# A change to a kernel

A Trainium2 kernel in raw Bass for eight cores. Each change is traced through the code before it is run; then its result is given, and at the end why.

## The inputs

From the reference program:

~~~python
D_MODEL = 2048
BATCH = 8
SEQ = 2048
DEPTH = 1
HEAD_DIM = 128
N_HEADS_SB = 8
N_HEADS_FOX = 8
D_SB = N_HEADS_SB * HEAD_DIM
D_FOX = N_HEADS_FOX * HEAD_DIM
D_FF = -(-8 * D_MODEL // (3 * 256)) * 256
Q_BLOCK = 128
RMS_EPS = 1e-6
SPLIT_SIZES = (D_SB, D_SB, D_SB, D_FOX, D_FOX, D_FOX, N_HEADS_FOX, D_MODEL, D_MODEL)
SPLIT_POINTS = (D_SB, 2 * D_SB, 3 * D_SB,
                3 * D_SB + D_FOX, 3 * D_SB + 2 * D_FOX, 3 * D_SB + 3 * D_FOX,
                3 * D_SB + 3 * D_FOX + N_HEADS_FOX,
                3 * D_SB + 3 * D_FOX + N_HEADS_FOX + D_MODEL)
D_IN = 3 * D_SB + 3 * D_FOX + N_HEADS_FOX + 2 * D_MODEL
kernel_name = "hybrid_stickbreak_forgetting_gated_block"
def setup_inputs(seed: int = 0) -> dict:
    key = jax.random.key(seed)
    ks = jax.random.split(key, 14)
    f32 = jnp.float32
    def dense(k, fan_in, fan_out):
        return jax.random.normal(k, (DEPTH, fan_in, fan_out), f32) * (fan_in ** -0.5)
    def gain(k):
        return 1.0 + 0.02 * jax.random.normal(k, (DEPTH, D_MODEL), f32)
    return {
        "x": jax.random.normal(ks[0], (BATCH, SEQ, D_MODEL), f32),
        "norm_mix_pre": gain(ks[1]),
        "norm_mix_post": gain(ks[2]),
        "w_in": dense(ks[3], D_MODEL, D_IN),
        "b_forget": 3.0 + 0.1 * jax.random.normal(ks[4], (DEPTH, N_HEADS_FOX), f32),
        "w_branch_sb": dense(ks[5], D_SB, D_MODEL),
        "w_branch_fox": dense(ks[6], D_FOX, D_MODEL),
        "w_out": dense(ks[7], D_MODEL, D_MODEL),
        "norm_ffn_pre": gain(ks[8]),
        "norm_ffn_post": gain(ks[9]),
        "w_ffn_gate": dense(ks[10], D_MODEL, D_FF),
        "w_ffn_up": dense(ks[11], D_MODEL, D_FF),
        "w_ffn_down": dense(ks[12], D_FF, D_MODEL),
    }
~~~

## The kernel

This version passes the check below. Parts that the changes do not touch are left out, as marked.

~~~python
import numpy as np
import ml_dtypes
from contextlib import ExitStack
import concourse.bass as bass
import concourse.mybir as mybir
from concourse.bass_utils import run_bass_kernel_spmd
F32 = mybir.dt.float32
BF16 = mybir.dt.bfloat16
U8 = mybir.dt.uint8
AF = mybir.ActivationFunctionType
ALU = mybir.AluOpType
AX = mybir.AxisListType
D = 2048
S = 2048
NH = 8
HX = 2 * NH
DFF = 5632
KC = D // 128
FC = DFF // 128
NB = S // 128
TH = 1024
TB = TH // 128
EPS = 1e-6
SCALE = 128 ** -0.5
COL_F = 6144
COL_GSB = 6152
BASE = 16512
ARENA = 212736
M = 118.125
LAG = 6500
NXS = 5
NST = 5
M5, M4, M3, M1, M2, M7, M6 = range(7)
NM = FC
NQ = 7 * NM
LEAD = 8
GSEQ = [(0, 0), (0, 1), (1, 0), (1, 1), (2, 0), (2, 1)]
FRONT = {1: "K0 F0 K1 F1", 2: "Q0 Q1 K2 F2 Q2", 3: "V0 V1 V2 K3 F3 Q3"}
def front_order():
    out = [FRONT.get(i, "").split() for i in range(4)]
    todo = ["V3"] + [f"{n}{i}" for i in range(4, NB) for n in "KFQV"]
    for i in range(4, NB):
        m = todo.index(f"V{i}") + 1 - min(i - 3, 4) if i < NB - 1 else len(todo)
        out.append(todo[:m])
        del todo[:m]
    return [[(it[0], int(it[1:])) for it in its] for its in out]
def attention_pieces():
    out = []
    for hx in range(HX):
        for i in range(NB - 1, -1, -1):
            n = 128 * (i + 1)
            if n > 1024:
                out.append((hx, i, 1024, n, False))
            out.append((hx, i, 0, min(n, 1024), True))
    return out
class Plan:
    def __init__(self):
        P = self.pieces = attention_pieces()
# ... lines 59 to 62 left out
        self.before = {}
# ... lines 64 to 74 left out
        def retire(step, lim, banks=None):
            for it in list(waiting):
                if it[1] < lim and (banks is None or self.bank[it[0]] in banks):
                    waiting.remove(it)
                    self.copies[step].append(it[0])
                    self.ev_count[it[0]] = len(self.ev_count) + 1
        def take(key, b, step):
            assert all(self.bank[w[0]] != b for w in waiting), key
            self.bank[key] = b
            self.before[key] = held.get(b)
            held[b] = key
        def product(step, it):
# ... lines 87 to 99 left out
        def value(step, q):
            nonlocal no_, npv
            hx, c, b0 = q
            key = (hx, "o", c)
            if b0 == 0:
                take(key, 6 + no_ % 2, step)
                no_ += 1
            self.tensor[step].append((hx, "o", c, b0))
            if b0 + 8 >= 4 * c + 4:
                npv += 1
                self.pv_count[hx, c] = npv
                waiting.append((key, step))
# ... lines 112 to 184 left out
    def queue(pvq, clock, hx, i):
        c, r = divmod(i, 4)
        if r == 0:
            for b0 in range(0, 4 * c + 4, 8):
                pvq.append((clock + LAG, (hx, c, b0)))
    def late_rows(self, g):
        P = self.pieces
        if g == self.steps:
            return [(HX - 1, 0)]
        hx, i, a, b, last = P[g]
        if i == NB - 1:
            return [(hx - 1, 0)] if not last and hx > NH else []
        return [(hx, i + 1)] if last else []
    @staticmethod
    def gates():
        return [(HX, "g", gi, tc, a) for gi in range(len(GSEQ)) for tc in range(2) for a in range(2)]
    def fill(self, hx):
        if hx == HX - 1:
            return [(HX, "n", 0)] * 4 + self.gates()[:-8]
        its = [(hx + 1, kind, t, a) for kind in "kqv" for t in range(4) for a in range(2)]
        if hx == 0:
            its[16:16] = [(1, "c", 3)]
            its[12:12] = [(1, "c", 2)]
            its[8:8] = [(1, "c", 1)]
        return its
def build_nc():
    nc = bass.Bass("TRN2", target_bir_lowering=False)
    wqkv_t = nc.dram_tensor("wqkv_t", [48, 128, KC, 128], F32, kind="ExternalInput").ap()
    wf_t = nc.dram_tensor("wf_t", [128, KC, 8], F32, kind="ExternalInput").ap()
    wg_t = nc.dram_tensor("wg_t", [32, 128, KC, 128], F32, kind="ExternalInput").ap()
    wb_t = nc.dram_tensor("wb_t", [KC, 128, 2 * NH, 128], F32, kind="ExternalInput").ap()
    wo_t = nc.dram_tensor("wo_t", [16, 128, 4, 512], F32, kind="ExternalInput").ap()
    wfg_t = nc.dram_tensor("wfg_t", [FC, 128, KC, 128], F32, kind="ExternalInput").ap()
    wfu_t = nc.dram_tensor("wfu_t", [FC, 128, KC, 128], F32, kind="ExternalInput").ap()
    wfd_t = nc.dram_tensor("wfd_t", [44, 128, 4, 512], F32, kind="ExternalInput").ap()
    bf_d = nc.dram_tensor("bfg", [128, 128], F32, kind="ExternalInput").ap()
    cbf_d = nc.dram_tensor("cbf", [128, 3 * 128], BF16, kind="ExternalInput").ap()
    cf_d = nc.dram_tensor("cf32", [128, 4 * 128 + 1], F32, kind="ExternalInput").ap()
    xn = nc.dram_tensor("x", [S, D], F32, kind="ExternalInput").ap()
    grow = nc.dram_tensor("grow", [4, 128, D], F32, kind="ExternalInput").ap()
    out = nc.dram_tensor("out", [S, D], F32, kind="ExternalOutput").ap()
    OTs = nc.dram_tensor("OTs", [HX, 128, S], BF16).ap()
    Ls = nc.dram_tensor("Ls", [NH, NB, 128], F32).ap()
    mixs = nc.dram_tensor("mixs", [S, D], F32).ap()
    hs = nc.dram_tensor("hs", [S, D], F32).ap()
    u2s = nc.dram_tensor("u2s", [S, D], BF16).ap()
    ffs = nc.dram_tensor("ffs", [S, D], F32).ap()
    with ExitStack() as top:
        top.enter_context(nc.sbuf_tensor("arena", [128, ARENA], U8))
        def at(name, kb, shape, dtype):
            return nc.alloc_sbuf_tensor_at(name, shape, dtype, offset=BASE + int(kb * 1024))
        def sem(name):
            return top.enter_context(nc.semaphore(name))
        def sems(name, n):
            return [sem(f"{name}{i}") for i in range(n)]
# ... lines 240 to 265 left out
        V = [at("V0", 203.75, [128, NB, 128], BF16), at("V1", M + 10, [128, NB, 128], BF16)]
        Ost = [at(f"Ost{i}", M + i, [128, 512], BF16) for i in range(2)]
        WT = [at("WT0", 38.125, [128, 12, 512], BF16), at("WT1", M + 14, [128, 16, 512], BF16)]
# ... lines 269 to 276 left out
        OT = [at(f"OT{i}", M + k, [128, TH], BF16) for i, k in enumerate(
# ... lines 278 to 297 left out
        YS = {M1: E1[:, :, :], M5: Y22, M4: E2[:, :, :], M6: Y12, M7: Y21, M3: E4[:, :, :], M2: Y11}
# ... lines 299 to 309 left out
        for i in range(4):
            t = top.enter_context(nc.psum_tensor(f"ps{i}", [128, 1024], F32))
# ... lines 312 to 315 left out
        P = plan.pieces
        NP = plan.steps
        NSB = NP // 2
        front = front_order()
        def flat(t):
            return t[:, :, :].rearrange("p a b -> p (a b)")
        def uTs(k, a, b):
            return uTh[a // TH][:, k, a % TH:a % TH + b - a]
        items = [wqkv_t[hh // NH * 24 + j * 8 + hh % NH] for hh in range(HX) for j in (1, 0, 2)]
        items += [wg_t[c + j * KC] for c, j in GSEQ] + [wb_t[0], wb_t[1]]
        NA = len(items)
        for hf in range(2):
# ... lines 328 to 331 left out
        LAST = [len(items) - 1, len(items) + 43]
        for hf in range(2):
            items += [wfd_t[i] for i in range(44)]
        NW = len(items)
        NL = NW - 11
        JF = [LAST[0] + 1, LAST[1] + 1]
        def bf_tile(j):
            if j >= NL:
                return wl[j - NL]
            return ring[j % 4] if j < NA else ring[ring_n(j)]
        def ring_n(j):
            if j < JF[0]:
                return (j - NA + 4) % 6
            hf = int(j >= JF[1])
            return (ring_n(LAST[hf] - 5) + 4 + j - JF[hf]) % 6
        def stage(j):
            if j < 3:
                return (wst[0], wst[1], wsx)[j]
            return wst[(j - 3) % 2] if j < NA else wst[stage_n(j)]
        def stage_n(j):
            if j < JF[0]:
                return (j - NA + 2) % 3
            hf = int(j >= JF[1])
            return (stage_n(LAST[hf] - 2) + j - JF[hf]) % 3
        casts, loads = {}, {}
        for first, end in ((NA, JF[0]), (JF[0], JF[1]), (JF[1], NW)):
# ... lines 358 to 381 left out
        def block_slot(hf, m, x):
            a, b = block_home[m, x]
            return (stage_n(LAST[hf] - 2) + a) % 3, b
        block_count, half_loads = {}, {}
        for hf in range(2):
            for m, x in block_order:
                k = block_slot(hf, m, x)
                half_loads[k] = half_loads.get(k, 0) + 1
                block_count[hf, m, x] = 16 * half_loads[k]
        def comb_tile(hf, q):
            return comb[(2 * ring_n(LAST[hf] - 5) + q) % 12]
        s_cbf, s_cf, s_g1, s_bfg, s_wf = (sem(n) for n in ("cbf_in", "cf_in", "g1_in", "bfg_in", "wf_in"))
        s_x = sems("x_in", NXS)
# ... lines 395 to 418 left out
        s_half = [sems(f"w_half{i}_", 2) for i in range(3)]
        s_pd, s_es, s_cd, s_ca = (sem(n) for n in ("prod_mm", "ysum_done", "comb_dve", "comb_act"))
        s_ac, s_dv = sem("ff_act"), sem("ff_dve")
        s_fi, s_fh, s_fd, s_fo = (sem(n) for n in ("fb_in", "fhb_in", "fin_done", "fin_out"))
# ... lines 423 to 426 left out
        def x_count(i):
            return 16 * (i // NXS + 1)
        def w_load(e, j, s, n):
            e.dma_start(out=flat(stage(j)), in_=items[j].rearrange("p a b -> p (a b)")).then_inc(s, n)
        def w_arrived(e, j):
            if j < 3:
                e.wait_ge(s_w0[j], 16)
            elif j < 6:
                e.wait_ge(s_w0[(j - 3) % 2], 16 * ((j - 3) // 2 + 2))
            elif j < NA:
                e.wait_ge(s_wa[(j - 3) % 2], 16 * ((j - 4) // 2))
            elif j < NA + 2:
                e.wait_ge(s_wb[j - NA], 16)
            else:
                e.wait_ge(s_wc[stage_n(j)], arrived[j])
        def cast_count(j):
            return j - 2
        def w_ready(e, j):
            e.wait_ge(s_cast, cast_count(j))
        def copied(e, key):
            e.wait_ge(s_ev, plan.ev_count[key])
        def rows_turned(e, hx, i):
            row = plan.turned[hx, i]
            e.wait_ge(s_wt[row % 4], 16 * (row // 4 + 1))
        def gate_n(hf, c, j, tc):
            return 64 * hf + 4 * c + 2 * j + tc + 1
        def branch_n(hf, c, j, tc):
            if hf == 0 and c < 2:
                return 4 * j + 2 * c + tc + 1
            return 64 * hf + 4 * c + 2 * j + tc + 1
        def stored(e, s, n=32):
            for k in range(NST):
                e.wait_ge(s_st[s][k], 16 * len(range(k, n, NST)))
# ... lines 460 to 474 left out
        TURNS = (1, 3, 5, 7, 9, 11, 12, 13)
        def used_by(its):
            return [it for it in its if it[1] in "kqvg" and it[-1] == 0 and (it[1] == "g" and it[3] == 0 or it[1] != "g" and it[2] == 0)]
        def w_index(it):
            if it[1] == "g":
                return 3 * HX + it[2]
            return 3 * it[0] + "kqv".index(it[1])
        def mix_order(hf):
            out_ = []
            for c in range(0 if hf else 3, KC + 2):
                if c < KC:
                    out_ += [("gate", c, 0), ("gate", c, 1)]
                if c >= (2 if hf else 4):
                    out_.append(("branch", c - 2, None))
            return out_
        used_at = {}
        for (hx, kind, *q), n in plan.pj_count.items():
            if kind in "kqv" and q[0] == 3:
                used_at[3 * hx + "kqv".index(kind)] = (s_pj, n)
            elif kind == "g" and q[1] == 1:
                used_at[3 * HX + q[0]] = (s_pj, n)
# ... lines 496 to 498 left out
        for hf in range(2):
# ... lines 500 to 507 left out
        for hf in range(2):
# ... lines 509 to 513 left out
        def w_freed(e, j):
            e.wait_ge(*used_at[j])
        def tensor_front(e):
            for i in range(NB):
# ... lines 518 to 529 left out
                for kind, b in front[i]:
# ... lines 531 to 533 left out
                    if kind == "F":
# ... lines 535 to 541 left out
                        continue
                    n = "KQV".index(kind)
                    if b == 0:
                        e.wait_ge(s_cast0, n + 1)
# ... lines 546 to 557 left out
        def tensor_bank_free(e, key):
            if plan.before[key] is not None:
                copied(e, plan.before[key])
            elif plan.bank[key] < 2:
                e.wait_ge((s_fk, s_fv)[plan.bank[key]], 4)
            else:
                e.wait_ge(s_ua, NB)
                e.wait_ge(s_ud, NB)
# ... lines 566 to 699 left out
                            ins = e.matmul(out=bt, lhsT=w[:, k, :], rhs=uTs(k, t0, t0 + 512),
                                           start=(k == 0), stop=(k == KC - 1))
                        ins.then_inc(s_gt, 1)
                jw += 1
            return jw
        def tensor_out(e, s, jw, ng, nchunks=4):
            hf = s % 2
            for n in range(nchunks):
                for g in range(ng):
                    w = flat(bf_tile(jw))
                    w_ready(e, jw)
                    if n == 0 and s < 2:
                        e.wait_ge(s_mg, 32 * hf + 8 * g + 8)
                    if n == 0 and s >= 2:
                        e.wait_ge(s_dv, dve_n(hf, 2 * g + 1, V_A22))
                    for tb in range(TB):
                        if g == 0:
                            if n:
                                e.wait_ge(s_oq, 32 * s + 8 * (n - 1) + tb + 1)
                            elif s < 2:
                                if tb == 0:
                                    e.wait_ge(s_sg, 64 * hf + 64)
                                elif tb == 4:
                                    e.wait_ge(s_br, 64 * hf + 64)
                            else:
                                e.wait_ge(s_dv, dve_n(hf, NM // 2 - 1, (V_CG, V_CG, V_WG, V_WG, V_A11, V_CU, V_WU, V_A21)[tb]))
                                if tb == 0:
                                    e.wait_ge(s_ac, act_n(hf, NM // 2 - 1, A_G11))
                        for k in range(4):
                            lhs = Mg[g][:, k, tb * 128:(tb + 1) * 128] if s < 2 else aT[:, 4 * g + k, tb * 128:(tb + 1) * 128]
                            ins = e.matmul(out=banks[tb], lhsT=lhs, rhs=w[:, k * 512:(k + 1) * 512],
                                           start=(g == 0 and k == 0), stop=(g == ng - 1 and k == 3))
                        if g == ng - 1:
                            ins.then_inc(s_op, 1)
                    if g < ng - 1:
                        ins.then_inc(s_used, 1)
                    jw += 1
            return jw
        A_S5G, A_G12, A_CPG, A_XG, A_G21, A_G11, A_S5U, A_G22, A_CPU, A_XU = range(10)
        V_DG, V_WG, V_CG, V_DU, V_A12, V_WU, V_A21, V_A11, V_CU, V_A22 = range(10)
        def act_n(hf, p, what):
            return 10 * (NM // 2 * hf + p) + what + 1
        def dve_n(hf, p, what):
            return 10 * (NM // 2 * hf + p) + what + 1
        def comb_made(e, hf, q):
            m, t = divmod(q, 7)
            n = NM * hf + m
            if t in (M4, M3):
                e.wait_ge(s_ca, 2 * n + (t == M4) + 1)
            else:
                e.wait_ge(s_cd, 5 * n + (M5, M1, M2, M7, M6).index(t) + 1)
        def comb_free(e, hf, q):
            if q < 12:
                w_freed(e, LAST[hf] - 5 + q // 2)
            else:
                e.wait_ge(s_pd, NQ * hf + q - 12 + 1)
        def block_in(e, hf, m, x):
            a, b = block_slot(hf, m, x)
            e.wait_ge(s_half[a][b], block_count[hf, m, x])
            return half[a][b]
        BANK = {M5: 2, M4: 3, M3: 2, M1: 0, M2: 3, M7: 0, M6: 1}
        def tensor_gateup(e, hf):
            for q in range(NQ):
                m, t = divmod(q, 7)
                p, up = divmod(m, 2)
                bank = 4 * up + BANK[t]
                comb_made(e, hf, q)
                if m == 0 and t in (M4, M3, M1, M7, M6):
                    e.wait_ge(s_es, 5 * hf + {M4: 1, M3: 2, M7: 3, M6: 4, M1: 5}[t])
                if t == M3:
                    e.wait_ge(s_ac, act_n(hf, p, A_S5U if up else A_S5G))
                elif t in (M1, M2):
                    e.wait_ge(s_dv, dve_n(hf, p, V_DU if up else V_DG))
                elif t in (M7, M6):
                    e.wait_ge(s_ac, act_n(hf, p, A_CPU if up else A_CPG))
                elif p == 0:
                    e.wait_ge(s_oq, 32 * (hf + 1) + 24 + bank + 1)
                else:
                    e.wait_ge(s_dv, dve_n(hf, p - 1, V_A21 if up else V_WG))
                w = comb_tile(hf, q)
                for k in range(8):
                    ins = e.matmul(out=banks[bank], lhsT=w[:, k, :], rhs=YS[t][:, k, :],
                                   start=(t in (M5, M4) and k == 0), stop=(k == 7), skip_group_check=True)
                ins.then_inc(s_pd, 1)
        def tensor_last(e, jw):
            for tb in range(TB):
                e.wait_ge(s_oq, 96 + 16 + tb + 1)
                for f in range(FC):
                    if tb == 0 and f % 4 == 0:
                        w_ready(e, jw + f // 4)
                    ins = e.matmul(out=banks[tb], lhsT=aT[:, f, tb * 128:(tb + 1) * 128],
                                   rhs=flat(wl[f // 4])[:, (f % 4) * 512:(f % 4 + 1) * 512],
                                   start=(f == 0), stop=(f == FC - 1))
                ins.then_inc(s_lp, 1)
        def tensor_program(e):
            tensor_front(e)
            tensor_attention(e)
            jw = NA
            for hf in range(2):
                jw = tensor_mix(e, hf, jw)
                jw = tensor_out(e, hf, jw, 4)
            for hf in range(2):
                tensor_gateup(e, hf)
                jw = tensor_out(e, 2 + hf, jw, 11, 4 - hf)
            tensor_last(e, jw)
        def scalar_front_stat(e, i):
            e.wait_ge(s_x[i % NXS], x_count(i))
            e.activation(out=sqj[:, :], in_=xs[i % NXS][:, :], func=AF.Square,
                         accum_out=rs1[:, i:i + 1]).then_inc(s_stat, 1)
            if i == 0:
                e.wait_ge(s_cf, 16)
            e.wait_ge(s_stat, 3 * i + 1)
            e.activation(out=rs1[:, 16 + i:17 + i], in_=rs1[:, i:i + 1], func=AF.Ln, scale=1.0 / D,
                         bias=eps_f).then_inc(s_stat, 1)
            e.wait_ge(s_stat, 3 * i + 2)
            e.activation(out=rs1[:, 32 + i:33 + i], in_=rs1[:, 16 + i:17 + i], func=AF.Exp,
                         scale=-0.5).then_inc(s_stat, 1)
# ... lines 817 to 867 left out
        NP_ROWS = NH * NB
# ... lines 869 to 873 left out
        def scalar_norm(e, hx, i):
            row = plan.turned[hx, i]
            n = 128 * (i + 1)
            rc = mx[:, row % 2 * 8 + 4:row % 2 * 8 + 5]
            e.wait_ge(s_rc, row - NP_ROWS + 1)
            e.activation(out=Wr[row % 4][:, 0:n], in_=Wr[row % 4][:, 0:n], func=AF.Copy, scale=rc).then_inc(s_wn, 1)
# ... lines 880 to 932 left out
        def scalar_hpass(e, hf, which):
            for n in which:
                if n % 2:
                    scalar_hsum(e, hf, n // 2)
                    scalar_hroot(e, hf, n // 2)
        def scalar_hsum(e, hf, tb):
            k = hf * TB + tb
            e.wait_ge(s_h1, k + 1)
            e.activation(out=ub[hf][:, :], in_=hb[hf][:, :], func=AF.Square,
                         accum_out=st1[hf][:, 0:1]).then_inc(s_hq, 1)
        def scalar_hroot(e, hf, tb):
            k = hf * TB + tb
            e.wait_ge(s_hq, k + 1)
            if tb:
                e.wait_ge(s_h2, k)
            e.activation(out=st1[hf][:, 1:2], in_=st1[hf][:, 0:1], func=AF.Ln, scale=1.0 / D,
                         bias=eps_f).then_inc(s_hr, 1)
            e.wait_ge(s_hr, 2 * k + 1)
            e.activation(out=st1[hf][:, 1:2], in_=st1[hf][:, 1:2], func=AF.Exp, scale=-0.5).then_inc(s_hr, 1)
# ... lines 952 to 969 left out
        def scalar_rows(e, s):
            c0 = (0, 8, 16)[s]
            e.wait_ge(s_rr, s + 1)
            e.activation(out=rst[:, c0:c0 + 8], in_=rst[:, 56:64], func=AF.Ln, scale=1.0 / D,
                         bias=eps_f).then_inc(s_rl, 1)
            e.wait_ge(s_rl, 2 * s + 1)
            e.activation(out=rst[:, c0:c0 + 8], in_=rst[:, c0:c0 + 8], func=AF.Exp, scale=-0.5).then_inc(s_rl, 1)
        def scalar_comb(e, hf, q):
            m, t = divmod(q, 7)
            if t not in (M4, M3):
                return
            src = block_in(e, hf, m, 22 if t == M4 else 11)
            comb_free(e, hf, q)
            e.activation(out=flat(comb_tile(hf, q)), in_=flat(src), func=AF.Copy).then_inc(s_ca, 1)
        g11, g12, g21, x22, y22, s5 = (t[:, :] for t in tmp)
        def scalar_evac(e, hf, q):
            m, t = divmod(q, 7)
            p, up = divmod(m, 2)
            bank = banks[4 * up + BANK[t]]
            if t == M5:
                e.wait_ge(s_pd, NQ * hf + q + 1)
                if up:
# ... lines 992 to 997 left out
                if up:
                    e.wait_ge(s_dv, dve_n(hf, p, V_CG))
                    e.activation(out=x22, in_=x22, func=AF.Silu).then_inc(s_ac, 1)
            elif t == M1:
                e.wait_ge(s_pd, NQ * hf + q + 1)
                if p:
# ... lines 1004 to 1007 left out
                return
            elif t == M2:
                e.wait_ge(s_pd, NQ * hf + q + 1)
                if p:
# ... lines 1012 to 1014 left out
                e.activation(out=y22 if up else x22, in_=bank, func=AF.Copy).then_inc(s_ac, 1)
            if not up and t in (M3, M2, M7):
                e.wait_ge(s_pd, NQ * hf + q + 1)
                if p:
                    e.wait_ge(s_dv, dve_n(hf, p - 1, {M3: V_A12, M2: V_A21, M7: V_A11}[t]))
                e.activation(out={M3: g12, M2: g21, M7: g11}[t], in_=bank, func=AF.Silu).then_inc(s_ac, 1)
        def scalar_gateup(e, hf):
            for q in range(NQ):
# ... lines 1023 to 1036 left out
        def scalar_last(e):
            for tb in range(TB):
                e.wait_ge(s_lp, tb + 1)
                e.wait_ge(*((s_lq, tb) if tb else (s_oq, 120)))
                e.activation(out=junk[3][:, :], in_=banks[tb], func=AF.Square,
                             accum_out=ssum[:, tb * 4 + 3:tb * 4 + 4]).then_inc(s_lq, 1)
                e.wait_ge(s_ls, tb + 1)
                e.activation(out=rst[:, 49:50], in_=rst[:, 48:49], func=AF.Ln, scale=1.0 / D,
                             bias=eps_f).then_inc(s_lr, 1)
                e.wait_ge(s_lr, 2 * tb + 1)
                e.activation(out=rst[:, 49:50], in_=rst[:, 49:50], func=AF.Exp, scale=-0.5).then_inc(s_lr, 1)
                last_store(e, tb, 1)
        def last_store(e, tb, q):
            qs = slice(q * 1024, (q + 1) * 1024)
            t_ = TB + tb
            e.wait_ge(s_ld, 2 * tb + q + 1)
            e.dma_start(out=out[t_ * 128:(t_ + 1) * 128, qs], in_=zb[tb % 3][:, qs]).then_inc(s_lo[q][tb % 3], 16)
        def scalar_program(e):
            scalar_front(e)
            scalar_attention(e)
            for hf in range(2):
                scalar_mix(e, hf)
                scalar_out(e, hf)
            for hf in range(2):
                scalar_gateup(e, hf)
                scalar_out(e, 2 + hf, 4 - hf)
            scalar_last(e)
        def vector_cast(e, j):
            w_arrived(e, j)
            if j in (4, 5, 6):
                e.wait_ge((s_pk, s_pq, s_pv0)[j - 4], 4)
            elif j >= NL:
                if j == NL:
                    e.wait_ge(s_pd, 2 * NQ)
            elif j >= JF[0] and (j - JF[0]) % 44 < 6:
                hf, n = divmod(j - JF[0], 44)
                e.wait_ge(s_pd, NQ * hf + NQ - 12 + 2 * n + 2)
            elif j >= NA + 2:
                w_freed(e, j - 6)
            elif j >= NA:
                if j == NA:
                    e.wait_ge(s_pv, plan.npv)
            elif j >= 7:
                w_freed(e, j - 4)
            e.tensor_copy(out=flat(bf_tile(j)), in_=flat(stage(j))).then_inc(s_cast, 1)
        def vector_front_scale(e, i):
            e.wait_ge(s_stat, 3 * i + 3)
            if i == 0:
                e.wait_ge(s_g1, 16)
            if i >= 2:
                e.wait_ge(s_tp, 2 * (i - 2) + 2)
            e.scalar_tensor_tensor(out=ut[i % 2][:, :], in0=xs[i % NXS][:, :], scalar=rs1[:, 32 + i:33 + i],
                                   in1=g1[:, :], op0=ALU.mult, op1=ALU.mult).then_inc(s_u, 1)
        def vector_front(e):
            e.memset(ap=rs1[:, 63:64], constant=1.0).then_inc(s_warm, 1)
            vector_front_scale(e, 0)
            for i in range(NB):
# ... lines 1094 to 1103 left out
                for kind, b in front[i]:
                    if b % 4 != 3 or kind == "F":
                        continue
                    n = "KQV".index(kind)
                    e.wait_ge((s_pk, s_pq, s_pv0)[n], b // 4 + 1)
                    if kind == "V":
# ... lines 1110 to 1127 left out
        def vector_recip(e, hx, i):
            row = plan.turned[hx, i]
            p = row % 2
            e.wait_ge(s_ex, row - NP_ROWS + 1)
            e.reciprocal(out=mx[:, p * 8 + 4:p * 8 + 5], in_=mx[:, p * 8 + 3:p * 8 + 4]).then_inc(s_rc, 1)
        def vector_products(e, its):
            for it in its:
                if it[1] == "c" and it[2] == 3:
                    copied(e, (1, "c", 2))
                    e.tensor_scalar(out=cumL[:, :], in0=za[:, :], scalar1=mx[:, 0:1], scalar2=None,
                                    op0=ALU.add).then_inc(s_cum, 1)
                for u in used_by([it]):
                    if w_index(u) + 2 < NA:
                        vector_cast(e, w_index(u) + 2)
# ... lines 1142 to 1184 left out
        def vector_branch(e, hf, c, j):
            for tc in range(2):
                e.wait_ge(s_bp, branch_n(hf, c, j, tc))
                e.wait_ge(s_sg, gate_n(hf, c, j, tc))
                t = sgt[(4 * c + 2 * j + tc) % 12]
                e.tensor_tensor(out=t[:, :], in0=banks[4 + 2 * j + tc], in1=t[:, :], op=ALU.mult).then_inc(s_br, 1)
        def vector_uses(e, jw):
            for j in casts[jw]:
                vector_cast(e, j)
            return jw + 1
        def vector_mix(e, hf, jw):
            if hf == 0:
                for j in range(2):
                    for c in range(2):
                        if (j, c) == (1, 1):
                            vector_cast(e, NA)
                        vector_branch(e, 0, c, j)
                for j in range(NA + 1, NA + 4):
                    vector_cast(e, j)
            for what, c, j in mix_order(hf):
                jw = vector_uses(e, jw)
                if what == "branch":
                    for j in range(2):
                        vector_branch(e, hf, c, j)
                    if hf == 1:
                        vector_hpass(e, 0, hp0[c])
            return jw
        def vector_hpass(e, hf, which):
            for n in which:
                if n % 2 == 0:
                    continue
                vector_h(e, hf, n // 2)
                vector_u2(e, hf, n // 2)
        def vector_h(e, hf, tb):
            k = hf * TB + tb
            e.wait_ge(s_rl, 2 * hf + 2)
            e.wait_ge(s_hb, 16 * (k + 1))
            e.wait_ge(s_xb, 16 * (k + 1))
            e.scalar_tensor_tensor(out=hb[hf][:, :], in0=hb[hf][:, :], scalar=rst[:, 8 * hf + tb:8 * hf + tb + 1],
                                   in1=xb[hf][:, :], op0=ALU.mult, op1=ALU.add).then_inc(s_h1, 1)
        def vector_u2(e, hf, tb):
            k = hf * TB + tb
            e.wait_ge(s_g2[hf], 16)
            e.wait_ge(s_hr, 2 * k + 2)
            e.scalar_tensor_tensor(out=ub[hf][:, :], in0=hb[hf][:, :], scalar=st1[hf][:, 1:2], in1=g2[hf][:, :],
                                   op0=ALU.mult, op1=ALU.mult).then_inc(s_h2, 1)
        def vector_out(e, s, jw, ng, nchunks=4):
            for n in range(nchunks):
                for g in range(ng):
                    jw = vector_uses(e, jw)
                    if s in (1, 2) and jw > LAST[s - 1] - 3:
                        for q in range(2):
                            vector_comb(e, s - 1, 2 * (jw - LAST[s - 1] + 2) + q)
                    if n == 3 and s == 1 and g < 3:
                        vector_sums(e, 0, 2 * g, min(2 * g + 2, 5))
                    elif n == 3 and s == 2 and g < 4:
                        vector_sums(e, 1, g, g + 1)
                    if g < ng - 1:
                        continue
                    for tb in range(TB):
                        k = 8 * n + tb
                        if k == 0:
                            e.wait_ge(s_gm[s], 16)
                        e.wait_ge(s_op, 32 * s + k + 1)
                        if k >= NST:
                            e.wait_ge(s_st[s][k % NST], 16 * (k // NST))
                        elif s == 0 and k == 0:
                            e.wait_ge(s_mg, 32)
                        elif s >= 2 and k == 0:
                            e.wait_ge(s_dv, dve_n(s - 2, NM // 2 - 1, V_A22))
                        e.tensor_tensor(out=ost[s][k % NST][:, :], in0=banks[tb], in1=gm[s][:, n * 512:(n + 1) * 512],
                                        op=ALU.mult).then_inc(s_oe, 1)
            if s == 0:
                vector_rows(e, 0)
            return jw
        def vector_rows(e, s):
            e.wait_ge(s_oq, 32 * s + 32)
            if s:
                e.wait_ge(s_rl, 2 * s)
            e.tensor_reduce(out=rst[:, 56:64], in_=ssum[:, 0:32].rearrange("p (a b) -> p a b", b=4), axis=AX.X,
                            op=ALU.add).then_inc(s_rr, 1)
        def vector_sums(e, hf, first, end):
            for n in range(first, end):
                if n == 0:
                    for tb in range(TB):
                        e.wait_ge(s_t2[tb], 16 * (hf + 1))
                    e.wait_ge(s_mg, 64)
                    if hf:
                        e.wait_ge(s_pd, NQ)
                elif n == 4 and hf:
                    stored(e, 2)
                if n in (2, 3):
                    e.wait_ge(s_es, 5 * hf + n - 1)
                o, a, b, op = ((E2[:, :, :], Y21, Y11, ALU.subtract), (E4[:, :, :], Y12, Y22, ALU.subtract),
                               (Y21, Y21, Y22, ALU.add), (Y12, Y11, Y12, ALU.add),
                               (E1[:, :, :], Y11, Y22, ALU.add))[n]
                e.tensor_tensor(out=o, in0=a, in1=b, op=op).then_inc(s_es, 1)
        def vector_comb(e, hf, q):
            m, t = divmod(q, 7)
            if t in (M4, M3):
                return
            xa, xb_, op = {M1: (11, 22, ALU.add), M5: (11, 12, ALU.add), M6: (21, 11, ALU.subtract),
                           M7: (12, 22, ALU.subtract), M2: (21, 22, ALU.add)}[t]
            a, b = block_in(e, hf, m, xa), block_in(e, hf, m, xb_)
            comb_free(e, hf, q)
            e.tensor_tensor(out=flat(comb_tile(hf, q)), in0=flat(a), in1=flat(b), op=op).then_inc(s_cd, 1)
        def vector_evac(e, hf, q):
            m, t = divmod(q, 7)
            p, up = divmod(m, 2)
            ba, bb, bc, bd = banks[4 * up:4 * up + 4]
            xx = y22 if up else x22
            if t in (M5, M1, M2) or t == M3 and not up:
                return
            e.wait_ge(s_pd, NQ * hf + q + 1)
            if t == M4:
                e.wait_ge(s_ac, act_n(hf, p, A_S5U if up else A_S5G))
                if p == 0:
                    e.wait_ge(s_oq, 32 * (hf + 1) + 24 + 4 * up + 1)
                elif up:
                    e.wait_ge(s_dv, dve_n(hf, p - 1, V_A11))
                e.tensor_tensor(out=ba, in0=bd, in1=s5, op=ALU.subtract).then_inc(s_dv, 1)
            elif t == M3:
                if p == 0 and hf == 0:
                    stored(e, 1)
                    e.wait_ge(s_oq, 64)
                elif p == 0:
                    e.wait_ge(s_op, 96)
                elif p in (16, 18):
                    vector_tail_free(e, hf, p)
                e.tensor_tensor(out=aT[:, 2 * p, 512:1024], in0=bc, in1=g12, op=ALU.mult).then_inc(s_dv, 1)
            elif t == M7:
                e.wait_ge(s_ac, act_n(hf, p, A_XU if up else A_G21))
                e.tensor_tensor(out=xx, in0=bc, in1=xx, op=ALU.subtract).then_inc(s_dv, 1)
                if up:
                    e.tensor_tensor(out=aT[:, 2 * p + 1, 0:512], in0=bd, in1=g21, op=ALU.mult).then_inc(s_dv, 1)
                    e.tensor_tensor(out=aT[:, 2 * p, 0:512], in0=ba, in1=g11, op=ALU.mult).then_inc(s_dv, 1)
            elif t == M6:
                e.wait_ge(s_dv, dve_n(hf, p, V_WU if up else V_WG))
                e.tensor_tensor(out=xx, in0=bb, in1=xx, op=ALU.add).then_inc(s_dv, 1)
                if up:
                    e.wait_ge(s_ac, act_n(hf, p, A_G22))
                    e.wait_ge(s_dv, dve_n(hf, p, V_CU))
                    e.tensor_tensor(out=aT[:, 2 * p + 1, 512:1024], in0=xx, in1=x22, op=ALU.mult).then_inc(s_dv, 1)
        def vector_tail_free(e, hf, p):
            if hf == 0:
                e.wait_ge(s_h2, 2 * TB)
                if p == 18:
                    e.wait_ge(s_hs, 16 * 2 * TB)
                    e.wait_ge(s_u2, 16 * 2 * TB)
            elif p == 18:
                e.wait_ge(s_fo, 16 * TB)
        def vector_gateup(e, hf):
            for q in range(NQ):
                if q:
                    vector_evac(e, hf, q - 1)
                if q + LEAD < NQ:
                    vector_comb(e, hf, q + LEAD)
                elif q % 2 == 0:
                    vector_cast(e, JF[hf] + (q - NQ + LEAD) // 2)
                if q == 1 and hf:
                    vector_sums(e, 1, 4, 5)
                elif q == 5:
                    vector_rows(e, hf + 1)
                tb = q // 28
                if tb < TB and hf == 0 and q % 28 == 17:
                    vector_h(e, 1, tb)
                elif 1 <= tb <= TB and hf == 0 and q % 28 == 3:
                    vector_u2(e, 1, tb - 1)
                elif tb < TB and hf == 1 and q % 28 == 17:
                    e.wait_ge(s_fi, 16 * (tb + 1))
                    e.wait_ge(s_fh, 16 * (tb + 1))
                    e.wait_ge(s_rl, 6)
                    e.scalar_tensor_tensor(out=fb0[:, :], in0=fb0[:, :], scalar=rst[:, 16 + tb:17 + tb], in1=fh0[:, :],
                                           op0=ALU.mult, op1=ALU.add).then_inc(s_fd, 1)
            vector_evac(e, hf, NQ - 1)
        def vector_last(e):
            for tb in range(TB):
                f_, h_ = zb[tb % 3], zh[tb % 3]
                e.wait_ge(s_lq, tb + 1)
                if tb >= 3:
                    e.wait_ge(s_lo[1][tb % 3], 16 * (tb // 3))
                e.tensor_tensor(out=f_[:, 1536:2048], in0=banks[tb], in1=gm[3][:, 1536:2048], op=ALU.mult).then_inc(s_lm, 1)
                if tb:
                    e.wait_ge(s_lr, 2 * tb)
                e.tensor_reduce(out=rst[:, 48:49], in_=ssum[:, tb * 4:tb * 4 + 4], axis=AX.X, op=ALU.add).then_inc(s_ls, 1)
                e.wait_ge(s_lr, 2 * tb + 2)
                e.wait_ge(s_zb[tb % 3], 16 * (tb // 3 + 1))
                e.wait_ge(s_zh[tb % 3], 16 * (tb // 3 + 1))
                e.wait_ge(s_lm, tb + 1)
                for q in range(2):
                    qs = slice(q * 1024, (q + 1) * 1024)
                    e.scalar_tensor_tensor(out=f_[:, qs], in0=f_[:, qs], scalar=rst[:, 49:50], in1=h_[:, qs],
                                           op0=ALU.mult, op1=ALU.add).then_inc(s_ld, 1)
        def vector_program(e):
            vector_front(e)
            vector_attention(e)
            jw = NA
            for hf in range(2):
                jw = vector_mix(e, hf, jw)
                jw = vector_out(e, hf, jw, 4)
            for hf in range(2):
                vector_gateup(e, hf)
                jw = vector_out(e, 2 + hf, jw, 11, 4 - hf)
            for j in range(jw, NW):
                jw = vector_uses(e, j)
            vector_last(e)
        def pool_front(e):
            for j in range(3):
                w_arrived(e, j)
                e.tensor_copy(out=flat(bf_tile(j)), in_=flat(stage(j))).then_inc(s_cast0, 1)
            e.memset(ap=Pr[:, :], constant=1.0).then_inc(s_pr, 1)
            pool_load(e, 6)
        def pool_load(e, j):
            e.wait_ge(s_cast, cast_count(j - 2))
            w_load(e, j, s_wa[(j - 3) % 2], 16)
        def pool_bias(e, h, part):
            if h >= NH:
                return
            src = Ls[h:h + 1, 8 * part:8 * part + 8, :].rearrange("h b t -> h (b t)").broadcast_to([128, 1024])
            dst = Lhi if part else Llo[h % 2]
            e.wait_ge(s_Ls, 16)
            e.dma_start(out=dst[:, :], in_=src).then_inc(s_Lh if part else s_Ll[h % 2], 16)
        def pool_store(e, key):
            hx, c = key[0], key[2]
            n = plan.ev_count_o[hx, c]
            copied(e, key)
            e.dma_start(out=OTs[hx, :, c * 512:(c + 1) * 512], in_=Ost[n % 2][:, :]).then_inc(s_os[n % 2], 16)
        def pool_ot(e, h, hf):
            for c in (2 * hf, 2 * hf + 1):
                n = plan.ev_count_o[h, c]
                e.wait_ge(s_os[n % 2], 16 * (n // 2 + 1))
            e.dma_start(out=OT[h][:, :], in_=OTs[h, :, hf * TH:(hf + 1) * TH]).then_inc(s_ot[int(h > 8)], 16)
        def pool_products(e, its):
            for it in its:
                if it[1] == "c" and it[2] == 3:
                    e.wait_ge(s_cum, 1)
                    e.dma_start(out=Ls.rearrange("h b t -> (h b) t"), in_=cumL[:, :]).then_inc(s_Ls, 16)
                for u in used_by([it]):
                    if w_index(u) + 4 < NA:
                        pool_load(e, w_index(u) + 4)
# ... lines 1425 to 1454 left out
        def pool_merge(e, hf, c):
            for tc in range(2):
                e.wait_ge(s_br, branch_n(hf, c, 1, tc))
                t0, t1 = (sgt[(4 * c + 2 * j + tc) % 12] for j in range(2))
                e.tensor_tensor(out=Mg[c // 4][:, c % 4, tc * 512:(tc + 1) * 512], in0=t0[:, :], in1=t1[:, :],
                                op=ALU.add).then_inc(s_mg, 1)
# ... lines 1461 to 1480 left out
        def pool_hpass(e, hf, which):
            for n in which:
                if n % 2 == 0:
                    pool_hload(e, hf, n // 2)
                else:
                    pool_hstore(e, hf, n // 2)
                    pool_u2store(e, hf, n // 2)
        def pool_hload(e, hf, tb):
            k = hf * TB + tb
            rows = slice(k * 128, (k + 1) * 128)
            if tb == 0:
                stored(e, hf)
            else:
                e.wait_ge(s_hs, 16 * k)
                e.wait_ge(s_u2, 16 * k)
            e.dma_start(out=hb[hf][:, :], in_=mixs[rows, :]).then_inc(s_hb, 16)
            e.dma_start(out=xb[hf][:, :], in_=xn[rows, :]).then_inc(s_xb, 16)
        def pool_hstore(e, hf, tb):
            k = hf * TB + tb
            e.wait_ge(s_h1, k + 1)
            e.dma_start(out=hs[k * 128:(k + 1) * 128, :], in_=hb[hf][:, :]).then_inc(s_hs, 16)
        def pool_u2store(e, hf, tb):
            k = hf * TB + tb
            e.wait_ge(s_h2, k + 1)
            e.dma_start(out=u2s[k * 128:(k + 1) * 128, :], in_=ub[hf][:, :]).then_inc(s_u2, 16)
# ... lines 1506 to 1555 left out
        def pool_program(e):
            pool_front(e)
            pool_attention(e)
            for hf in range(2):
                pool_mix(e, hf)
                pool_out(e, hf, mixs)
            for hf in range(2):
                pool_gateup(e, hf)
                pool_out(e, 2 + hf, ffs, 4 - hf)
            pool_last(e)
        def sync_x(e, i):
            e.dma_start(out=xs[i % NXS][:, :], in_=xn[i * 128:(i + 1) * 128, :]).then_inc(s_x[i % NXS], 16)
# ... lines 1568 to 1570 left out
            sync_x(e, 0)
            e.dma_start(out=g1[:, :], in_=grow[0]).then_inc(s_g1, 16)
            e.dma_start(out=bfg[:, :], in_=bf_d).then_inc(s_bfg, 16)
            e.dma_start(out=wf32[:, :, :], in_=wf_t).then_inc(s_wf, 16)
            for i in range(1, 4):
                sync_x(e, i)
                w_load(e, i - 1, s_w0[i - 1], 16)
            sync_x(e, 4)
            for i in range(NB):
                if i + NXS < NB:
                    e.wait_ge(s_u, i + 1)
                    sync_x(e, i + NXS)
                if i == 12:
                    for j in (3, 4):
                        e.wait_ge(s_cast0, j - 2)
                        w_load(e, j, s_w0[j - 3], 16)
                if i == 15:
                    e.wait_ge(s_cast, cast_count(3))
                    w_load(e, 5, s_w0[0], 16)
        def sync_turn(e, hx, i):
            c, r = divmod(i, 4)
            row = plan.turned[hx, i]
            if hx < NH:
                e.wait_ge(s_wp, row + 1)
            else:
                e.wait_ge(s_wn, row - NP_ROWS + 1)
            if c + 2 < 4:
                e.wait_ge(s_pv, plan.pv_count[hx, c + 2])
            elif hx:
                e.wait_ge(s_pv, plan.pv_count[hx - 1, c - 2])
            e.dma_start_transpose(out=WT[c % 2][:, 0:i + 1, r * 128:(r + 1) * 128],
                                  in_=Wr[row % 4][:, 0:(i + 1) * 128]).then_inc(s_wt[row % 4], 16)
        def sync_attention(e):
            for g in range(NP):
                hx, i, a, b, last = P[g]
                if hx < NH:
                    if last:
                        sync_turn(e, hx, i)
                else:
                    for q in plan.late_rows(g):
                        sync_turn(e, *q)
            for q in plan.late_rows(NP):
                sync_turn(e, *q)
        def sync_block(e, hf, n):
            m, x = block_order[n]
            k = NM * hf + m
            if n < 6:
                if n % 2 == 0:
                    e.wait_ge(s_cast, cast_count(LAST[hf] - 2 + n // 2))
            elif x == 22:
                e.wait_ge(s_cd, 5 * (k - 1) + 4)
            elif x == 21:
                e.wait_ge(s_cd, 5 * (k - 1) + 4)
                e.wait_ge(s_ca, 2 * (k - 1) + 2)
            else:
                e.wait_ge(s_cd, 5 * (k - 2) + 5)
                if x == 11:
                    e.wait_ge(s_ca, 2 * (k - 2) + 1)
            p, up = divmod(m, 2)
            src = (wfu_t if up else wfg_t)[2 * p + x // 20]
            a, b = block_slot(hf, m, x)
            e.dma_start(out=flat(half[a][b]), in_=src[:, 8 * (x % 10 - 1):8 * (x % 10), :].rearrange("p a b -> p (a b)")
                        ).then_inc(s_half[a][b], 16)
        def sync_load(e, j):
            if j >= JF[0] and (j - JF[0]) % 44 < 3:
                hf, n = divmod(j - JF[0], 44)
                e.wait_ge(s_cd, 5 * NM * (hf + 1) - (5, 1, 0)[n])
                e.wait_ge(s_ca, 2 * NM * (hf + 1) - (2, 0, 0)[n])
            elif j >= NA + 3:
                e.wait_ge(s_cast, cast_count(j - 3))
            else:
                e.wait_ge(s_cast, cast_count(NA - 1))
            w_load(e, j, s_wc[stage_n(j)], 16)
        def sync_uses(e, jw):
            for j in loads[jw]:
                sync_load(e, j)
            return jw + 1
        def sync_u2T(e, hf, tb):
            t_ = hf * TB + tb
            if hf == 0:
                e.wait_ge(s_u2, 16 * TB)
                e.wait_ge(s_hs, 16 * TB)
            else:
                e.wait_ge(s_pd, NQ)
                e.wait_ge(s_u2, 16 * 2 * TB)
            e.dma_start_transpose(out=u2T[:, :, tb * 128:(tb + 1) * 128],
                                  in_=u2s[t_ * 128:(t_ + 1) * 128, :]).then_inc(s_t2[tb], 16)
        def sync_program(e):
            sync_front(e)
            sync_attention(e)
            jw = NA
            for j in range(NA + 2, NA + 7):
                sync_load(e, j)
            for hf in range(2):
                for _ in mix_order(hf):
                    jw = sync_uses(e, jw)
                for n in range(4):
                    for g in range(4):
                        if 0 <= jw - (LAST[0] - 6) < 3:
                            sync_block(e, 0, 2 * (jw - LAST[0] + 6))
                            sync_block(e, 0, 2 * (jw - LAST[0] + 6) + 1)
                        jw = sync_uses(e, jw)
                        if hf == 1 and 4 * n + g in TURNS:
                            sync_u2T(e, 0, TURNS.index(4 * n + g))
            for hf in range(2):
                for n in range(6, len(block_order)):
# ... lines 1677 to 1679 left out
                for n in range(4 - hf):
                    for g in range(11):
                        if hf == 0 and 0 <= jw - (LAST[1] - 6) < 3:
                            sync_block(e, 1, 2 * (jw - LAST[1] + 6))
                            sync_block(e, 1, 2 * (jw - LAST[1] + 6) + 1)
                        jw = sync_uses(e, jw)
                        if hf == 0 and g in (2, 5, 8) and n * 3 + g // 3 < TB:
# ... lines 1687 to 1697 left out
            def _(e):
                sync_program(e)
            @block.tensor
            def _(e):
                tensor_program(e)
            @block.scalar
            def _(e):
                scalar_program(e)
            @block.vector
            def _(e):
                vector_program(e)
            @block.gpsimd
            def _(e):
                pool_program(e)
# ... lines 1712 to 1720 left out
    before = (j // NB == s // NB) & (j % NB < s % NB)
# ... lines 1722 to 1725 left out
def make_in_maps(inputs, cores):
# ... lines 1727 to 1731 left out
    def tiles(w):
        w = np.asarray(w, np.float32)
        K_, N_ = w.shape
        return np.ascontiguousarray(w.reshape(K_ // 128, 128, N_ // 128, 128).transpose(2, 1, 0, 3))
    def wide(w):
        w = np.asarray(w, np.float32)
        K_, N_ = w.shape
        t = w.reshape(K_ // 512, 4, 128, N_ // 512, 512).transpose(3, 0, 2, 1, 4)
        return np.ascontiguousarray(t.reshape(-1, 128, 4, 512))
# ... lines 1741 to 1762 left out
def kernel(**inputs):
    nc = build_nc()
    in_maps = make_in_maps(inputs, list(range(8)))
    res = run_bass_kernel_spmd(nc, in_maps, core_ids=list(range(8)))
    out = np.stack([np.asarray(r["out"], np.float32) for r in res.results])
    return out
~~~

## The check

Each version is built for the chip and then run in the instruction-level simulator with its race detector on. The run must end, and the outputs must be finite and agree with the reference within bounds. A version can fail by a data race, a semaphore race, a deadlock, NaN or inf, wrong values, a read of memory that it has not written, or a refusal by the build. The simulator fills memory that was never written with NaN and refuses most reads of bytes that still belong to an earlier tile.

## Change 1, to the kernel above

~~~diff
--- before.py
+++ after.py
@@ -747,7 +747,7 @@
             if t in (M4, M3):
                 e.wait_ge(s_ca, 2 * n + (t == M4) + 1)
             else:
-                e.wait_ge(s_cd, 5 * n + (M5, M1, M2, M7, M6).index(t) + 1)
+                e.wait_ge(s_cd, 5 * n + (M5, M1, M7, M2, M6).index(t) + 1)
         def comb_free(e, hf, q):
             if q < 12:
                 w_freed(e, LAST[hf] - 5 + q // 2)
@@ -1234,7 +1234,7 @@
                     jw = vector_uses(e, jw)
                     if s in (1, 2) and jw > LAST[s - 1] - 3:
                         for q in range(2):
-                            vector_comb(e, s - 1, 2 * (jw - LAST[s - 1] + 2) + q)
+                            vector_comb(e, s - 1, (0, 1, 2, 3, 5, 4, 6, 7)[2 * (jw - LAST[s - 1] + 2) + q])
                     if n == 3 and s == 1 and g < 3:
                         vector_sums(e, 0, 2 * g, min(2 * g + 2, 5))
                     elif n == 3 and s == 2 and g < 4:
@@ -1338,7 +1338,7 @@
                 if q:
                     vector_evac(e, hf, q - 1)
                 if q + LEAD < NQ:
-                    vector_comb(e, hf, q + LEAD)
+                    vector_comb(e, hf, q + LEAD + {3: 2, 4: -1, 5: -1}.get(q % 7, 0))
                 elif q % 2 == 0:
                     vector_cast(e, JF[hf] + (q - NQ + LEAD) // 2)
                 if q == 1 and hf:
@@ -1618,7 +1618,7 @@
                 if n % 2 == 0:
                     e.wait_ge(s_cast, cast_count(LAST[hf] - 2 + n // 2))
             elif x == 22:
-                e.wait_ge(s_cd, 5 * (k - 1) + 4)
+                e.wait_ge(s_cd, 5 * (k - 1) + 3)
             elif x == 21:
                 e.wait_ge(s_cd, 5 * (k - 1) + 4)
                 e.wait_ge(s_ca, 2 * (k - 1) + 2)
~~~

### Trace

1. The hunks, in order:
   - `comb_made`: the index tuple for `s_cd` becomes (M5, M1, M7, M2, M6). TensorE uses it before reading a `comb` tile.
   - `vector_out`: the eight prologue combinations are issued through (0,1,2,3,5,4,6,7).
   - `vector_gateup`: the steady combination index q + 8 is shifted by +2, -1, -1 at q % 7 = 3, 4, 5.
   - `sync_block`, x == 22: the wait before the DMA into a weight half buffer drops from 5(k-1)+4 to 5(k-1)+3.

2. The encoding is `M5, M4, M3, M1, M2, M7, M6 = range(7)`. VectorE therefore makes t = 0, 3, 4, 5, 6, while `vector_comb` returns at once for M4 and M3 (t = 1, 2). Each call on another t increments `s_cd` once.

3. Prologue: `jw` after `vector_uses` runs from LAST-2 to LAST+1, so the argument 2*(jw-LAST+2)+q covers 0..7. The issued order is M5, (M4), (M3), M1, 5 = M7, 4 = M2, 6 = M6, then 7 = M5 of m=1. Counts for m=0 are M5 1, M1 2, M7 3, M2 4, M6 5, which match the new tuple. `comb_free` uses q//2, and 4//2 = 5//2, so the swap changes no ring wait.

4. Steady loop, m=1:
   - q=0 and q=1 target 8 and 9 (M4, M3; skipped).
   - q=2 targets 10 (M1), count 7.
   - q=3 targets 11+2 = 13, t = 6, which is M6, count 8.
   - q=4 targets 12-1 = 11, t = 4, M2, count 9.
   - q=5 targets 13-1 = 12, t = 5, M7, count 10.
   - q=6 targets 14, M5 of m=2, count 11.

   The real order is M5, M1, M6, M2, M7. The tuple says M5, M1, M7, M2, M6, so M6 and M7 are exchanged. The last trips, q=297, 298, 299, give 307, 305, 306: the same pattern, in range and with nothing omitted.

5. Does TensorE read M7's tile early? For tile 12 it waits for `s_cd` 8, which M6 meets; its earlier M2 product waited for 9, still short of 10. However, product 10 (M1, up) waits for `V_DU`, issued by `vector_evac(8)` at vector step 9, after the M7 combination at step 5. The VectorE queue is strict FIFO by the Trainium skill's PSUM page, so this read is probably protected by that later increment, though not by the semaphore meant for it. M6 waits for 10 and M2 for 9, both sufficient.

6. Can the reorder deadlock? The M6 combination at step 3 needs `comb_free` for 13, `s_pd` of at least 2, while `vector_evac(2)` has already waited for 3. Block 21 of m waits for 5(m-1)+4, all earlier combinations. No cycle appears there.

7. What does the relaxed load guard? `block_home` and `block_order` are in omitted lines, so the slot reuse has to be read from the waits. Blocks are read on VectorE as M5: 11,12; M1: 11,22; M7: 12,22; M2: 21,22; M6: 21,11. In the old order, `5 * (k - 1) + 4` with no `s_ca` wait means M7 of m=k-1 is the final reader. ScalarE reads 22 and 11, so the block without an ACT reader whose last reader is M7 is 12. Hence block 22 of k replaces block 12 of k-1. The new count of 3 fits that only if M7 is third.

8. Test with k=1 in hf 0: the wait is 3, and the prologue made M7 third. Sound. For k=2 the wait is 8, which step 4 shows is M6 of m=1; M7 of m=1, reading blocks 12 and 22, comes two combinations later at count 10. `sync_block` then issues the DMA into a half buffer that `vector_comb(12)` still has to read. M7's `block_in` is a `wait_ge` on a count already reached, so it does not hold back the overwrite.

9. Could another Sync wait cover M7? Block 21 of k=2 waits for `s_cd` 9 and `s_ca`; blocks 12 and 11 of k=2 wait for 5(k-2)+5 = 5. None reaches 10, whatever their order. The count 10 is first required by k=3's 12 and 11 blocks. Omitted lines 1677–1679 stand around the `range(6, len(block_order))` loop and are not guessed at. The same hole recurs for each following k and in the second half.

10. Weighing: the prologue agrees with the new counts, but the steady loop issues M6 third and M7 fifth. The weight-block DMA write and the VectorE read of block 12 then have no ordering from m=1 on. Wrong values could follow, but the race detector would meet the unordered accesses first. The forecast is a data race.

Verdict before the run: it fails with a data race (chance of passing: 4 in 100).

### Result

The version failed with a data race.

~~~text
RaceCondition: Single-core race (core 0)
WRITE(wsh1_1_184) without proper synchronization with prior op READ(wsh1_1_184) which is DVE instruction #1154, but this WRITE is only synchronized with DVE instructions through #1152. The current op is SDMA packets on HWDGE queue of SP (qSPDynamicHW) engines 0,1,2,3,4,5,6,7,8,9,10,11,12,13,14,15 (#419 on engine 0).
Prior Instruction I-34573 : DVE TensorTensor out=[dt.bfloat16@comb8_195_set:[[1024, 128], [1, 1024]]] in=[dt.float32@wsh1_1_184_set:[[1024, 128], [1, 1024]], dt.float32@wsh2_1_186_set:[[1024, 128], [1, 1024]]] op=AluOpType.subtract  update:S[comb_dve]++1
Current Instruction I-1300 :  SP DMACopy out=[dt.float32@wsh1_1_184_set:[[1024, 128], [1, 1024]]] in=[dt.float32@wfg_t_set+787456:[[2048, 128], [1, 1024]]] queue=qSPDynamicHW mode=Copy oob_is_err=True cce_op=AluOpType.bypass single_packet=False ant_dge_precooked=True  update:S[w_half1_1]+=16
~~~

## Trying a fix

Steps 4 and 8 found it: DVE #1154 is M7 of m=1, subtracting wsh2_1 from wsh1_1; count 8 reaches only #1152, M6. Offset 787456 is wfg_t tile 3, second half: block 22, k=2. The steady order must issue M7 third, M2 fourth and M6 last.

~~~diff
--- before.py
+++ after.py
@@ -1339,5 +1339,5 @@
                     vector_evac(e, hf, q - 1)
                 if q + LEAD < NQ:
-                    vector_comb(e, hf, q + LEAD + {3: 2, 4: -1, 5: -1}.get(q % 7, 0))
+                    vector_comb(e, hf, q + LEAD + {3: 1, 4: -1}.get(q % 7, 0))
                 elif q % 2 == 0:
                     vector_cast(e, JF[hf] + (q - NQ + LEAD) // 2)
~~~

Steps q=3, 4, 5 now target 12, 11, 13: M7, M2, M6 at counts 8, 9, 10, as the tuple and the prologue have them. Count 3 then covers block 12's last reader, and count 4 covers both readers of block 22. The last trips give 306, 305, 307. M7 early needs only s_pd 1 for tile 12, already reached. The left-out block_order is the remaining risk, a small one. Chance of passing: 95 in 100.

The patched version passed the check.

The printed order, with M7 third, satisfies both the count of 3 and the `comb_made` tuple, and the pass agrees with this; the patched version was not run on a chip. It cures the fault and gives up nothing of the change. The forecast's "both readers of block 22" is false: M1, M7 and M2 read it on VectorE, and M4 on ScalarE. That block 21 takes its buffer rests on the left-out `block_home`.

## Why change 1 failed

The deciding rule comes from the code: a count on `s_cd` covers only the combinations issued up to it, so it must include the old block's last reader. Before the change, M7 was fourth and the wait was for `5 * (k - 1) + 4`.

Block 21 of k = 2, waiting for 9, was likely exposed to the same late M7 (not run).

A chip would be exposed too: nothing in the code orders that DMA write after M7's read, so M7 could combine bytes of the wrong block (not run).

The trace in hindsight. The forecast of a data race was right; steps 4 and 8 decided it. Step 7 inferred from the waits, with `block_home` unprinted, that block 22 replaces block 12; the message confirms it.

Step 6 is false in "`vector_evac(2)` has already waited for 3". Tile 2 is M3 of m = 0, so `t == M3 and not up` returns before any wait. The needed `s_pd` of 2 is already met by `vector_evac(1)`, so the conclusion holds.

Step 5's mismatch between M6 and M7 in `comb_made` was real in the failing version and is gone in the patched version. Step 9 left unprinted lines open, and the reported race shows they add no protecting wait.

To carry over. When a change reorders the operations counted on one semaphore, or lowers a buffer-reuse wait on it, write out the issued order with its counts for both the prologue and the steady loop. Then check that each reuse wait's count, lowered or not, still includes the old contents' last reader, unless another wait orders that read.
